# A change to a kernel

A Trainium2 kernel in raw Bass. Each change is traced through the code before it is run; then its result is given, and at the end why.

## The inputs

From the reference program:

~~~python
D_MODEL = 1024
BATCH = 1
SEQ = 256
DEPTH = 1
DEC_BATCH = 8
DEC_SEQ = 1
PAST_LEN = 2048
PAGE_SIZE = 128
CONV_DIM = D_MODEL
CONV_W = 3
HEAD_DIM = 64
N_HEADS = D_MODEL // HEAD_DIM
N_KV = max(N_HEADS // 8, 1)
GROUP = N_HEADS // N_KV
WINDOW = 128
ATTN_BLOCK = 128
ATTN_SCALE = HEAD_DIM ** -0.5
N_BUCKETS = 32
MAX_DISTANCE = 128
NEG_INF = -1e30
N_EXPERTS = 32
TOP_K = 4
D_EXPERT = D_MODEL
SWIGLU_ALPHA = 1.702
SWIGLU_LIMIT = 7.0
MOE_BLOCK = 128
EPS = 1e-5
IN_SPLITS = (CONV_DIM, CONV_DIM, CONV_DIM, N_HEADS * HEAD_DIM, N_KV * HEAD_DIM, N_KV * HEAD_DIM, D_MODEL, D_MODEL)
IN_DIM = sum(IN_SPLITS)
kernel_name = 'hybrid_shortconv_swa_moe_step'
_drawn_inputs = setup_inputs
def setup_inputs(seed: int = 0) -> dict:
    key = jax.random.key(seed)
    ks = jax.random.split(key, 24)
    def nrm(k, shape, s):
        return jax.random.normal(k, shape, jnp.float32) * s
    win_buf = min(WINDOW, PAST_LEN)
    return {
        'x_prompt': nrm(ks[0], (BATCH, SEQ, D_MODEL), 1.0),
        'x_sample': nrm(ks[1], (DEC_BATCH, DEC_SEQ, D_MODEL), 1.0),
        'state_conv': nrm(ks[2], (DEPTH, DEC_BATCH, CONV_W - 1, CONV_DIM), 1.0),
        'cache_k_win': nrm(ks[3], (DEPTH, DEC_BATCH, win_buf, N_KV, HEAD_DIM), 1.0),
        'cache_v_win': nrm(ks[4], (DEPTH, DEC_BATCH, win_buf, N_KV, HEAD_DIM), 1.0),
        'rel_bias': nrm(ks[5], (N_BUCKETS, N_HEADS), 0.5),
        'attn_norm_w': 1.0 + nrm(ks[6], (DEPTH, D_MODEL), 0.01),
        'w_in': nrm(ks[7], (DEPTH, D_MODEL, IN_DIM), D_MODEL ** -0.5),
        'conv_w': nrm(ks[8], (DEPTH, CONV_W, CONV_DIM), CONV_W ** -0.5),
        'q_norm_w': 1.0 + nrm(ks[9], (DEPTH, HEAD_DIM), 0.01),
        'k_norm_w': 1.0 + nrm(ks[10], (DEPTH, HEAD_DIM), 0.01),
        'sinks': nrm(ks[11], (DEPTH, N_HEADS), 0.5),
        'w_out': nrm(ks[12], (DEPTH, D_MODEL, D_MODEL), D_MODEL ** -0.5),
        'ffn_norm_w': 1.0 + nrm(ks[13], (DEPTH, D_MODEL), 0.01),
        'w_router': nrm(ks[14], (DEPTH, D_MODEL, N_EXPERTS), D_MODEL ** -0.5),
        'b_router': nrm(ks[15], (DEPTH, N_EXPERTS), 0.01),
        'w_up': nrm(ks[16], (DEPTH, N_EXPERTS, D_MODEL, 2 * D_EXPERT), D_MODEL ** -0.5),
        'b_up': nrm(ks[17], (DEPTH, N_EXPERTS, 2 * D_EXPERT), 0.01),
        'w_down': nrm(ks[18], (DEPTH, N_EXPERTS, D_EXPERT, D_MODEL), D_EXPERT ** -0.5),
        'b_down': nrm(ks[19], (DEPTH, N_EXPERTS, D_MODEL), 0.01),
    }
def setup_inputs(seed=0):
    import zlib
    import numpy as np
    out = dict(_drawn_inputs(seed))
    spreads = {}
    factors = {'q_norm_w': 8.0,
     'k_norm_w': 4.485,
     'sinks': 41.36,
     'b_up': 8.0,
     'b_down': 8.0,
     'b_router': 2.928}
    for name, (base, spread) in spreads.items():
        noise = np.random.default_rng([zlib.crc32(name.encode()), seed]).standard_normal(out[name].shape)
        drawn = base * np.exp(spread * noise) if base else spread * noise
        out[name] = __import__('jax').numpy.asarray(drawn.astype(out[name].dtype))
    for name, factor in factors.items():
        out[name] = (out[name] * factor).astype(out[name].dtype)
    return out
~~~

## The kernel

This version passes the check below. Parts that the changes do not touch are left out, as marked.

~~~python
from contextlib import ExitStack
import numpy as np
import concourse.bass as bass
from concourse import mybir
from concourse.alu_op_type import AluOpType as ALU
F32 = mybir.dt.float32
BF16 = mybir.dt.bfloat16
I32 = mybir.dt.int32
ACT = mybir.ActivationFunctionType
AX = mybir.AxisListType
D = 1024
SEQ, DEC = 256, 8
NT = SEQ + DEC
KT = D // 128
HD, NKV, GROUP = 64, 2, 8
# ... lines 16 to 19 left out
NE, TOPK = 32, 4
# ... lines 21 to 27 left out
PAIRS = NE // 2
# ... lines 29 to 32 left out
ROWS = 4
UP_CHUNKS, DOWN_CHUNKS = 4, 2
PAIR_CHUNKS = UP_CHUNKS + DOWN_CHUNKS
SINGLE = {10: 0, 11: 1}
FIRST_PLACE = {0: 0, 1: 1, 2: 2, 3: 3, 4: 4, 5: 5, 6: 6, 7: 7, 8: 0, 9: 1}
FIRST_ORDER = [0, 1, 11, 2, 3, 10, 7, 4, 5, 6, 8, 9]
MOVED_BEFORE = {10: 1, 12: 2, 13: 3}
HALF_FREED = FIRST_CHUNKS + 1
FREED = {j: HALF_FREED + n + 1 for n, j in enumerate(FIRST_PLACE)}
UNIT = [1, 2, 3, 0]
UNITS_KEPT = len(UNIT)
ODD, EVEN = 0, -PAIR_CHUNKS
assert 2 * PAIR_CHUNKS % UNITS_KEPT == 0
PAIRS2_TURNS = 2 * PAIR_CHUNKS // UNITS_KEPT
# ... lines 47 to 53 stand in the diff
def filled(c):
    return sum(32 * (n > 0) for n in range(c + 1) if place(n) == place(c))
def before(c, what="w"):
    r = RING.index((what, c)) - SLOTS
    return RING[r][1] + 1 if r >= 0 else 0
def slot(c, s):
    return 100 * c + s
XIN, BG, CG, QC, KC_, VC_, GC, GA = 0, 1024, 2048, 3072, 4096, 4224, 4352, 5376
C_ID, C_IOTA, C_SEL, C_BLK, C_TRI, C_ONE, C_BUCKET, C_N = 0, 128, 193, 227, 355, 483, 611, 739
V_ANORM, V_FNORM, V_CONV, V_QN, V_KN, V_N = 0, 8, 16, 40, 41, 42
def constants():
    c = np.zeros((128, C_N), np.float32)
    p = np.arange(128)
    c[:, C_ID:C_ID + 128] = np.eye(128)
# ... lines 68 to 73 left out
    far = exact + (np.log(np.maximum(rel, 1).astype(np.float32) / np.float32(exact))
                   / np.float32(np.log(MAXDIST / exact)) * np.float32(NBUCKET - exact)).astype(np.int32)
    bucket = np.where(rel < exact, rel, np.minimum(far, NBUCKET - 1))
    c[0:NBUCKET, C_BUCKET:C_BUCKET + 128] = bucket[None, :] == np.arange(NBUCKET)[:, None]
    c[:, C_SEL:C_SEL + NE + 2] = (p[:, None] % NE) == np.arange(NE + 2)[None, :] % NE
    return c
def tile_list():
    tiles = [("k", 0, 0, 0), ("v", 0, 1, 0)]
    groups = [("q", 0), ("q", 1), ("cg", 0), ("xin", 0), ("bg", 0), ("gc", 0),
              ("cg", 1), ("xin", 1), ("bg", 1), ("gc", 1), ("ga", 0), ("ga", 1)]
    for c, (kind, half) in enumerate(groups):
        tiles += [(kind, c + 1, j, 4 * half + j) for j in range(4)]
    return tiles
TILES = tile_list()
# ... lines 88 to 100 stand in the diff
    blocks = [(0, qi, kj) for qi in range(4) for kj in range(4) if qi + kj >= 3]
    if UNITS[u][0]:
        blocks += [(1, qi, kj) for qi in range(4) for kj in range(4) if qi + kj <= 3]
    return blocks
def prob_column(u, b, qi, kj):
    j = 4 * b + kj - 3 + qi if UNITS[u][0] else kj
    return slice(32 * j, 32 * j + 32)
def moves_of(u, queue):
    return (moves(u)[::2], moves(u)[1::2])[queue] if u else (moves(u), [])[queue]
MOVED, SYNC_MOVED = ([16 * sum(len(moves_of(v, q)) for v in range(u + 1)) for u in range(len(UNITS))] for q in range(2))
BIAS_MOVES = 12
SPLITS = 3
def plan():
    after = {n: [] for n in range(len(TILES))}
    after.update({slot(c, s): [] for c in SEVEN for s in range(7)})
    after[0].append(("rstd", 0))
    after[1].append(("vectors", 0))
    after[0].append(("square_in", 0))
    after[2] += [("square", 0), ("qknorm", 0), ("square_in", 1), ("bias_table", 0)]
    after[3].append(("square_in", 2))
    for j in range(1, 9, 2):
        after[j + 3] += [("squares", j), ("qknorm", j)]
        after[j + 4].append(("qknorm", j + 1))
        for d in (2, 3):
            if j + d < 9:
                after[j + 1 + d].append(("square_in", j + d))
    after[3].append(("v_rows", 0))
    after[5].append(("k_rows", 0))
    after[5].append(("state_cols", 0))
    after[7].append(("cache_cols", 0))
    for n, what in ((13, "s_scores"), (14, "s_exp"), (16, "s_norm"), (18, "s_turn"), (20, "s_values")):
        after[n].append((what, 0))
    for n, step in enumerate(SIDE_STEPS):
        after[step].append(("sides", n))
    for c in SEVEN:
        for n, step in enumerate(SUM_STEPS[c]):
            after[step].append(("sums", (c, n)))
    for n in after:
        for what in ("turn", "scores", "bias", "peak", "exp", "norm", "values"):
# ... lines 140 to 145 stand in the diff
    steps = [("anorm", 0), ("s_cols", 0)]
    for n in range(len(TILES)):
        c = TILES[n][1]
        if c not in SEVEN:
            steps.append(("tile", n))
            steps += after[n]
        elif TILES[n][2] == 0:
            for s in range(7):
                steps.append(("slot", (c, s)))
                steps += after[slot(c, s)]
    return steps
STEPS = plan()
V_TURNED, K_TURNED, CACHE_TURNED, QUERIES_MOVED, CONV_TURNED = 1, 2, 3, 4, 5
# ... lines 159 to 166 left out
FILLS_OF = {"slot": 0, "sides": 0, "sums": 0, "half": 0, "tile": 0, "square_in": 0, "split": 0, "qknorm": 0, "scores": 0, "bias": 0, "exp": 0, "norm": 0, "turn": 0, "peak": 0, "s_norm": 0, "s_exp": 0, "out": 0, "rms": 0,
# ... lines 168 to 170 left out
for _s in STEPS + BRANCH + [("x_turn", n) for n in range(4)]:
# ... lines 172 to 183 left out
BY_ACT = ("cg", "gc", "ga")
TILE_FULL, DVE_TILES, ACT_TILES = {}, {}, {}
FULL, DVE_READ, ACT_DONE, GATED, GATED_BEFORE, UNITS_BEFORE = {}, {}, {}, {}, {}, {}
LAST = SEVEN[-1]
def counts():
    full = d = a = g = units = 0
    for what, n in STEPS:
        if what == "scores" and UNITS[n][0]:
            units = n + 1
        elif what == "tile":
            DVE_TILES[n], ACT_TILES[n] = d, a
            full += 1
            TILE_FULL[n] = full
            if TILES[n][0] in BY_ACT:
                a += 1
            else:
                d += 1
            g += TILES[n][0] in ("gc", "ga")
# ... lines 202 to 217 stand in the diff
                if gated:
                    g += 1
                    GATED[c, name] = g
# ... lines 221 to 226 stand in the diff
after_seven = [seven_before(u) for u in range(len(UNITS))]
VECS = 4
class Count:
    def __init__(self, sem, base=0):
        self.sem, self.n = sem, base
    def next(self):
        self.n = self.n + 1
        return self.n
def build(nc, x_prompt, x_sample, state_conv, cache_k, cache_v, rel_bias, attn_norm_w, w_in, conv_w, q_norm_w,
          k_norm_w, sinks, w_out, ffn_norm_w, w_router, b_router, w_up, b_up, w_down, b_down, consts,
          y_prompt, y_sample, conv_prompt, k_prompt, v_prompt, conv_sample, k_sample, v_sample):
    with ExitStack() as ctx:
        def sb(name, shape, dt=F32):
# ... lines 240 to 274 left out
        cx = one.take(KT * (NT + 2)).rearrange("p (k n) -> p k n", k=KT)
# ... lines 276 to 283 left out
        probT = one.take(2048).rearrange("p (b h q) -> p b h q", b=2, h=8)
# ... lines 285 to 301 left out
        stage = [hn[:, 0, :], conv_row[:]]
# ... lines 303 to 375 left out
        pA = ctx.enter_context(nc.psum_tensor("pA", [128, 2048], F32))
        pB = ctx.enter_context(nc.psum_tensor("pB", [128, 2, 512], F32))
# ... lines 378 to 403 left out
        tile_full = sem("tile_full")
        tile_free_dve = sem("tile_free_dve")
        tile_free_act = sem("tile_free_act")
# ... lines 407 to 415 left out
        h_ready = sem("h_ready")
# ... lines 417 to 439 left out
        probT_ready = sem("probT_ready")
# ... lines 441 to 496 left out
        HALF = NT // 2
        K2 = KT // 2
        t1, r1, w_, c_, s_ = (b.rearrange("p (a n) -> p a n", a=2) for b in (tmp[:, 0, :], tmp[:, 1, :], rt[:], kT, vT))
        bank_x, bank_y = pB[:, 0, 0:NT], pB[:, 1, 0:NT]
        bank_u, bank_v = pA[:, 1024:1024 + NT], pA[:, 1536:1536 + NT]
        b11, b12 = hT[:, 0:K2, 0:HALF], hT[:, 0:K2, HALF:NT]
        b21, b22 = hT[:, K2:KT, 0:HALF], hT[:, K2:KT, HALF:NT]
        side1 = qT[:, 0:2, :].rearrange("p k n -> p (k n)").rearrange("p (k n) -> p k n", k=K2)
        side2 = qT[:, 2:4, :].rearrange("p k n -> p (k n)").rearrange("p (k n) -> p k n", k=K2)
        side4 = hn[:, 1, 256:256 + K2 * HALF].rearrange("p (k n) -> p k n", k=K2)
        side3 = [one.take(KT * NT // 4).rearrange("p (k n) -> p k n", k=K2), b12]
# ... lines 508 to 515 left out
        def pairs_of(b):
            return b.rearrange("p (a n) -> p a n", a=2)
        def quarter(tiles, c, name):
            n, m = int(name[1]) - 1, int(name[2]) - 1
            t = TILES[2 + 4 * (c - 1)][3] + 2 * n
            return tiles[:, t:t + 2, HALF * m:HALF * m + HALF]
# ... lines 522 to 526 left out
        def w_in_chunk(c):
# ... lines 528 to 531 left out
            kind, _, _, t = TILES[2 + 4 * (c - 1)]
# ... lines 533 to 543 left out
        def _(sp):
# ... lines 545 to 547 left out
            for n, (dst, src) in enumerate(w_in_chunk(0)):
# ... lines 549 to 553 left out
            for n, (dst, src) in enumerate(w_in_chunk(1)):
                sp.dma_start(dst, src).then_inc((q_half_loaded, ring_full[place(1)])[n // 2], 16)
            sp.dma_start(cst[:, C_ID + 128:], consts[:, C_ID + 128:]).then_inc(consts_loaded, 16)
            def move_blocks(u):
                sp.wait_ge(staging_cleared, 2)
                sp.wait_ge(prob_ready, u + 1)
                sp.wait_ge(probT_ready, u)
                for b, qi, kj in moves_of(u, 1):
                    dst = stage[b][32 * kj:32 * kj + 32].rearrange("p (h a c) -> p h a c", h=8, a=4)[:, :, qi]
# ... lines 563 to 590 left out
            def whole(b, i, turn):
                u = UNIT[turn % UNITS_KEPT]
                sp.dma_start(unit(u), rows_of(b, i)).then_inc(unit_full[u], 16)
            def half(b, i, turn, h):
                u = UNIT[turn % UNITS_KEPT]
                f = slice(SLOT * h, SLOT * h + SLOT)
                sp.dma_start(unit(u)[:, f], rows_of(b, i)[:, f]).then_inc((unit_half, unit_full)[h][u], 16)
            def early(b, i, turn, h, j, freed):
                u = UNIT[turn % UNITS_KEPT]
# ... lines 600 to 608 left out
            def pair(pairs2, odd, i):
                for b in range(PAIR_CHUNKS):
                    turn = (ODD if odd else EVEN) + b
                    sp.wait_ge(ring_free, 2 * PAIR_CHUNKS * pairs2 + (LOOP_FREED + turn - UNITS_KEPT + 1))
                    whole(b, i, turn)
# ... lines 614 to 657 left out
            for b in range(PAIR_CHUNKS):
                turn = PAIR_CHUNKS + b
                freed = turn - UNITS_KEPT
                for h in range(2):
                    j = 2 * freed + h
                    if j in EARLY:
                        early(b, 2, turn, h, j, PAIR1_FREED + j + 1)
# ... lines 665 to 671 left out
                    half(b, 2, turn, h)
# ... lines 673 to 675 left out
            for b in range(PAIR_CHUNKS):
                turn = 2 * PAIR_CHUNKS * (PAIRS // 2 - 1) + ODD + b
                sp.wait_ge(ring_free, LOOP_FREED + turn - UNITS_KEPT + 1)
                u = UNIT[turn % UNITS_KEPT]
                for h in range(2):
                    j = 2 * b + h
                    if j not in LAST_ROWS:
                        half(b, PAIRS - 1, turn, h)
                        continue
                    r = 0
                    for n, size in enumerate(LAST_ROWS[j]):
# ... lines 687 to 690 left out
            def store(fills):
                for k, (m, h) in enumerate(OUTPUTS):
# ... lines 693 to 723 left out
        def _(pool):
# ... lines 725 to 776 left out
            def move_blocks(u):
                pool.wait_ge(prob_ready, u + 1)
                if u:
                    pool.wait_ge(probT_ready, u)
                for b, qi, kj in moves_of(u, 0):
                    dst = stage[b][32 * kj:32 * kj + 32].rearrange("p (h a c) -> p h a c", h=8, a=4)[:, :, qi]
# ... lines 783 to 785 left out
            nc.gpsimd.memset(stage[0], 0.0).then_inc(staging_cleared, 1)
# ... lines 787 to 789 left out
            nc.gpsimd.memset(stage[1], 0.0).then_inc(staging_cleared, 1)
# ... lines 791 to 815 left out
        def _(act):
# ... lines 817 to 828 left out
            def raw_columns(h):
                act.wait_ge(x_halves, 2 * h + 2)
                for k in range(4):
                    o = 1024 + 512 * h + 128 * k
                    ins = nc.scalar.activation(xw[:, 4 * h + k, 128:256], pA[:, o:o + 128], ACT.Copy,
                                               scale=cols[:, V_ANORM + 4 * h + k:V_ANORM + 4 * h + k + 1])
                ins.then_inc(raw_act, 1)
# ... lines 836 to 847 left out
            for what, a in STEPS:
# ... lines 849 to 857 left out
                elif what == "tile":
                    kind, _, _, t = TILES[a]
                    if kind == "cg":
                        act.wait_ge(tile_full, TILE_FULL[a])
                        nc.scalar.activation(cx[:, t, 2:], pB[:, a % 2, 0:NT], ACT.Copy).then_inc(tile_free_act, 1)
                    elif kind in ("gc", "ga"):
                        act.wait_ge(tile_full, TILE_FULL[a])
                        if sigs >= 2:
                            act.wait_ge(sig_used, sigs - 1)
                        else:
                            act.wait_ge(qk_normed, 9)
                        nc.scalar.activation(tmp[:, sigs % 2, :], pB[:, a % 2, 0:NT],
                                             ACT.Sigmoid).then_inc(tile_free_act, 1)
                        sigs += 1
                elif what == "slot":
                    c, s = a
                    gated = (c, "c22") in ACT_DONE
                    if s == 0:
                        act.wait_ge(tile_full, FULL[c, 0])
                        if c - 1 in SEVEN:
                            act.wait_ge(tile_free_dve, DVE_READ[c - 1, "w"])
                        elif GATED_BEFORE[c]:
                            act.wait_ge(sig_used, GATED_BEFORE[c])
# ... lines 881 to 886 stand in the diff
                        if GATED_BEFORE[c]:
                            act.wait_ge(sig_used, GATED[c - 1, "c11"] if (c - 1, "c11") in GATED else GATED_BEFORE[c])
                        nc.scalar.activation(s_, pairs_of(bank_x), ACT.Sigmoid).then_inc(tile_free_act, 1)
                    elif s >= 4 and gated:
                        name, b = (("c22", c_), ("c12", w_), ("c21", r1))[s - 4]
                        act.wait_ge(tile_free_dve, DVE_READ[c, name])
                        nc.scalar.activation(b, b, ACT.Sigmoid).then_inc(tile_free_act, 1)
                elif what == "exp":
                    width = WIDTH[UNITS[a][0]]
                    act.wait_ge(prob_biased, a + 1)
                    for h in range(8):
                        nc.scalar.activation(prob[:, h, 0:width], prob[:, h, 0:width], ACT.Exp,
                                             bias=stat[:, 16 + h:17 + h], accum_out=stat[:, 24 + h:25 + h])
                    nc.scalar.activation(stat[:, 32:40], stat[:, 32:40], ACT.Exp).then_inc(exp_done, 1)
                elif what == "norm" and a:
                    width = WIDTH[UNITS[a][0]]
                    act.wait_ge(inverse_ready, a)
                    for h in range(8):
                        ins = nc.scalar.activation(prob[:, h, 0:width], prob[:, h, 0:width], ACT.Copy, scale=stat[:, 40 + h:41 + h])
                    ins.then_inc(prob_ready, 1)
                elif what == "split":
                    if a == 0:
                        act.wait_ge(bias_loaded, 16 * 8)
                        act.wait_ge(probT_ready, 3)
                    else:
                        act.wait_ge(bias_left, a)
                    nc.scalar.activation(up_parts[:, a], raw_up, ACT.Copy)
                    nc.scalar.activation(down_parts[a], raw_down, ACT.Copy).then_inc(bias_cast, 1)
# ... lines 915 to 921 left out
            for what, a in BRANCH:
                if what == "out":
# ... lines 924 to 930 left out
                    for h in ((0, 1) if a == 2 else (half,)):
# ... lines 932 to 934 left out
                        ins = nc.scalar.activation(hn[0:r, a, f], x[0:r, a, f], ACT.Square,
                                                   accum_out=stat[0:r, 2 * a + h:2 * a + h + 1])
                    if h == 1:
                        ins.then_inc(norm_sq, 1)
                elif what == "half":
# ... lines 940 to 942 left out
                    ins = nc.scalar.activation(hn[:, 1, f], x[:, 1, f], ACT.Square, accum_out=stat[:, 3 + a:4 + a])
                    if a == 1:
                        ins.then_inc(norm_sq, 1)
                elif what == "rms":
# ... lines 947 to 951 left out
                    nc.scalar.activation(hn[0:r, a, :], x[0:r, a, :], ACT.Copy,
                                         scale=stat[0:r, 12 + a:13 + a]).then_inc(hn_ready, 1)
            for n, a in enumerate((2, 0, 1)):
# ... lines 955 to 958 left out
            for n in (1, 3):
                act.wait_ge(first_full, n + 1)
                f = slice(256 * n, 256 * n + 256)
                nc.scalar.activation(xrow[:, f], first_xs(n), ACT.Copy).then_inc(first_rows_act, 1)
            def hn_split(n):
# ... lines 964 to 967 left out
                nc.scalar.activation(hn_two[:, 0], src, ACT.Copy).then_inc(hn_high, 1)
                act.wait_ge(hn_rest, n + 1)
                nc.scalar.activation(hn_two[:, 1], src, ACT.Copy).then_inc(hn_mid, 1)
                act.wait_ge(hn_low_ready, n + 1)
                nc.scalar.activation(src.bitcast(BF16), hn_two.rearrange("p c d -> p (c d)"), ACT.Copy).then_inc(hn_parts, 1)
            def pair(g, kind):
                turned = (early_aT if kind == "first" else aT).rearrange("p r s -> p (r s)")
                for e in range(2):
# ... lines 976 to 982 left out
                    if e == 0:
# ... lines 984 to 987 left out
                        nc.scalar.activation(turned, pA[:, 0:512], ACT.Copy).then_inc(aT_ready, 1)
# ... lines 989 to 991 left out
                nc.scalar.activation(turned, pA[:, 1024:1536], ACT.Copy).then_inc(aT_ready, 1)
                if kind == "whole":
                    act.wait_ge(down_done, 2 * g + 1)
                    nc.scalar.activation(y_pair[0:64, 0:512], pB[0:64, 0, :], ACT.Copy)
                    nc.scalar.activation(y_pair[64:128, 512:1024], pB[64:128, 0, :], ACT.Copy).then_inc(y_first, 1)
                    act.wait_ge(down_done, 2 * g + 2)
                    nc.scalar.activation(y_pair[64:128, 0:512], pB[64:128, 1, :], ACT.Copy).then_inc(y_ready, 1)
                    act.wait_ge(last_full, 2)
                    nc.scalar.activation(x[:, 1, 512:1024], pA[:, 1536:2048], ACT.Copy).then_inc(last_act, 1)
# ... lines 1001 to 1007 left out
                nc.scalar.activation(y_pair[0:64, 0:512], pB[0:64, 0, :], ACT.Copy)
                nc.scalar.activation(y_pair[0:64, 512:1024], pB[64:128, 0, :], ACT.Copy)
                act.wait_ge(down_done, 2 * g + 2)
                nc.scalar.activation(y_pair[64:128, 0:512], pB[0:64, 1, :], ACT.Copy).then_inc(y_ready, 1)
# ... lines 1012 to 1015 left out
                for h in range(2):
# ... lines 1017 to 1019 left out
                    nc.scalar.activation(y_parts[:, 0, f], y_pair[:, f], ACT.Copy, scale=gate_col).then_inc(y_high, 1)
                for h in range(2):
                    f = slice(512 * h, 512 * h + 512)
                    act.wait_ge(y_rest, 2 * g + (h + 1))
                    nc.scalar.activation(y_parts[:, 1, f], y_pair[:, f], ACT.Copy).then_inc(y_mid, 1)
# ... lines 1025 to 1036 left out
        def _(dve):
            V = nc.vector
            step = Count(dve_step)
            def link(ins):
                ins.then_inc(dve_step, 1)
                dve.wait_ge(dve_step, step.next())
# ... lines 1043 to 1050 left out
            V.memset(cx[:, :, 0:2], 0.0)
# ... lines 1052 to 1069 left out
            def finish(c, name):
                nonlocal freed
                kind = TILES[2 + 4 * (c - 1)][0]
                g = {"c11": s_, "c22": c_, "c12": w_, "c21": r1}[name]
                out = quarter(yc, c, name)
                dve.wait_ge(tile_free_act, ACT_DONE[c, name])
                if kind == "gc":
                    dve.wait_ge(tile_free_dve, DVE_READ[c, "r1"])
                    V.tensor_tensor(out, g, out, ALU.mult).then_inc(sig_used, 1)
                else:
                    dve.wait_ge(sig_used, freed)
                    dve.wait_ge(misc_free, misc.n)
                    link(V.tensor_tensor(g, g, quarter(ya, c, name), ALU.mult))
                    V.tensor_tensor(out, g, out, ALU.add).then_inc(sig_used, 1)
                freed += 1
# ... lines 1085 to 1093 stand in the diff
                if s == 0:
# ... lines 1095 to 1119 stand in the diff
                        times("c12", w_)
# ... lines 1121 to 1127 stand in the diff
                        finish(c, "c11")
                        if c == LAST:
                            finish(c, "c21")
            def add_weights(c, n):
                a11, a12, a21, a22 = weights(c)
                s1, s2, s3, s4 = weight_sums(c)
                done = 4 * SEVEN.index(c)
                if n == 0:
                    dve.wait_ge(*weights_loaded(c))
                    dve.wait_ge(ring_free, before(c, "s"))
                elif n == 1:
                    dve.wait_ge(sums_ready, done + 1)
                elif n == 3:
                    dve.wait_ge(sums_ready, done + 2)
                out, x0, x1, op = ((s1, a21, a22, ALU.add), (s2, s1, a11, ALU.subtract),
                                   (s3, a11, a21, ALU.subtract), (s4, a12, s2, ALU.subtract))[n]
                V.tensor_tensor(out, x0, x1, op).then_inc(sums_ready, 1)
            freed = 0
            for what, a in STEPS:
                if what == "slot":
# ... lines 1148 to 1150 left out
                elif what == "sides":
                    if a in (1, 3):
                        dve.wait_ge(h_ready, KT + (1 if a == 1 else 2))
                    side, x0, x1 = ((side1, b12, b11), (side2, b22, side1), (side3[0], b22, b12), (side4, b21, side2),
                                    (side3[1], b22, b12))[a]
                    V.tensor_tensor(side, x0, x1, ALU.subtract).then_inc(h_ready, 1)
# ... lines 1157 to 1159 left out
                elif what == "s_cols":
# ... lines 1161 to 1164 left out
                    ins = squared(1)
# ... lines 1166 to 1181 left out
                elif what == "tile":
                    kind, c, j, t = TILES[a]
                    src = pB[:, a % 2, 0:NT]
                    if j == 0 and (c - 1, "c21") in GATED:
                        finish(c - 1, "c21")
# ... lines 1187 to 1189 left out
                    if kind in ("k", "q", "v"):
                        dve.wait_ge(tile_full, TILE_FULL[a])
# ... lines 1192 to 1196 left out
                        if a == 0:
                            for k in range(KT):
                                V.tensor_tensor(hT[:, k, :], xw[:, k, :], rstd, ALU.mult).then_inc(h_ready, 1)
# ... lines 1200 to 1202 left out
                    elif kind == "xin":
                        dve.wait_ge(tile_full, TILE_FULL[a])
                        dve.wait_ge(tile_free_act, ACT_TILES[a])
                        V.tensor_tensor(cx[:, t, 2:], src, cx[:, t, 2:], ALU.mult).then_inc(tile_free_dve, 1)
                        dve.wait_ge(tile_free_dve, DVE_TILES[a] + 1)
                        w = [cols[:, V_CONV + 8 * j + t:V_CONV + 8 * j + t + 1] for j in range(3)]
                        taps = [cx[:, t, j:j + SEQ] for j in range(3)]
                        s_taps = [state_c[:, t, :, 0], state_c[:, t, :, 1], cx[:, t, 2 + SEQ:]]
# ... lines 1211 to 1221 left out
                    elif kind == "bg":
                        dve.wait_ge(tile_full, TILE_FULL[a])
                        V.tensor_tensor(yc[:, t, :], src, yc[:, t, :], ALU.mult).then_inc(tile_free_dve, 1)
                    elif kind == "gc":
                        dve.wait_ge(tile_free_act, ACT_TILES[a] + 1)
# ... lines 1227 to 1229 left out
                    elif kind == "ga":
                        dve.wait_ge(tile_free_act, ACT_TILES[a] + 1)
# ... lines 1232 to 1239 left out
                elif what == "squares":
# ... lines 1241 to 1243 left out
                    for h in range(2):
                        ins = V.tensor_scalar(squares[(a + 1) % 3][HD * h:HD * h + HD], b[HD - HD * h:2 * HD - HD * h, 0:NT],
                                              1.0 / HD, EPS, ALU.mult, ALU.add)
                    ins.then_inc(misc_free, 1)
                elif what == "qknorm":
# ... lines 1249 to 1252 left out
                    ins = V.scalar_tensor_tensor(out=dst, in0=dst, scalar=cols[:, w:w + 1], in1=rt_,
                                                 op0=ALU.mult, op1=ALU.mult)
                    if a == 0:
                        link(ins)
                        ins = V.tensor_copy(kR[:], kT[:, 0:SEQ][:, ::-1])
                    ins.then_inc(qk_normed, 1)
# ... lines 1259 to 1280 left out
                elif what == "bias":
                    q, t0 = UNITS[a]
# ... lines 1283 to 1290 left out
                    for kv in range(NKV):
                        ins = V.scalar_tensor_tensor(
# ... lines 1293 to 1296 left out
                    link(ins)
                elif what == "peak":
                    q, t0 = UNITS[a]
# ... lines 1300 to 1303 left out
                    m = stat[:, 16:24].rearrange("p (a b) -> p a b", a=2)
                    link(V.tensor_tensor(m, m, s, ALU.max))
                    link(V.tensor_scalar(stat[:, 16:24], stat[:, 16:24], -1.0, None, ALU.mult))
                    V.tensor_tensor(stat[:, 32:40].rearrange("p (a b) -> p a b", a=2), m, s,
                                    ALU.add).then_inc(prob_biased, 1)
                elif what == "norm":
                    width = WIDTH[UNITS[a][0]]
                    dve.wait_ge(exp_done, a + 1)
                    link(V.tensor_tensor(stat[:, 24:32], stat[:, 24:32], stat[:, 32:40], ALU.add))
                    if a:
                        V.reciprocal(stat[:, 40:48], stat[:, 24:32]).then_inc(inverse_ready, 1)
                        continue
                    link(V.reciprocal(stat[:, 40:48], stat[:, 24:32]))
                    for h in range(8):
# ... lines 1318 to 1330 stand in the diff
                    dst = ya[:].rearrange("p (kv j) n -> p kv j n", kv=NKV)
                    V.tensor_copy(dst[:, :, t0 // 2:t0 // 2 + 2, 128 * q:128 * q + 128],
                                  b.rearrange("p (kv j n) -> p kv j n", kv=NKV, j=2)).then_inc(misc_free, 1)
                elif what == "s_scores":
                    dve.wait_ge(s_table_loaded, 16 * 8)
                    for kv in range(NKV):
                        V.scalar_tensor_tensor(out=s_prob[:, kv], in0=misc_bank()[:, 0:2 * WIN].rearrange("p (m s) -> p m s", m=2),
                                               scalar=HD ** -0.5,
                                               in1=s_table[:, kv, 0:WIN].unsqueeze(1).to_broadcast([128, 2, WIN]),
                                               op0=ALU.mult, op1=ALU.add).then_inc(misc_free, 1)
                    dve.wait_ge(misc_free, misc.n)
                    m = stat[:, 48:52].rearrange("p (kv m) -> p kv m", kv=NKV)
                    sinks_ = s_table[:, :, WIN:WIN + 1].to_broadcast([128, NKV, 2])
                    link(V.tensor_reduce(stat[:, 48:52], s_prob.rearrange("p kv m s -> p (kv m) s"), AX.X, ALU.max))
# ... lines 1345 to 1356 left out
                elif what == "s_values":
                    b = misc_bank()
                    for kv in range(NKV):
                        src = b[HD * kv:HD * kv + HD, 0:64].rearrange("p (n j o) -> p o j n", j=4, o=2)
                        for odd in range(2):
                            ins = V.tensor_copy(ya[HD * odd:HD * odd + HD, 4 * kv:4 * kv + 4, SEQ:], src[:, odd])
                    ins.then_inc(misc_free, 1)
# ... lines 1364 to 1367 left out
                elif what == "conv_rows":
                    V.transpose(conv_blocks.rearrange("p (t r) -> p t r", r=32),
                                cx[:, :, SEQ - 22:SEQ + 2 + DEC]).then_inc(blocks_turned, 1)
            V.tensor_copy(count_w.rearrange("p a n -> p (a n)"), cst[:, C_TRI:C_TRI + 256])
            dve.wait_ge(wr_loaded, 32)
            for k in range(KT):
                ins = V.tensor_scalar(w_router_sb[:, k, :], w_router_sb[:, k, :],
                                      cols[:, V_FNORM + k:V_FNORM + k + 1], None, ALU.mult)
            ins.then_inc(wr_ready, 1)
# ... lines 1377 to 1384 left out
            for what, a in BRANCH:
                if what == "out":
                    a, half = a
                    r = TOK[a][1]
                    for h in ((0, 1) if a == 2 else (half,)):
# ... lines 1390 to 1399 left out
                        for j in range(4):
                            ins = V.tensor_tensor(xs, pB[32 * j:32 * j + DEC, h, :], xs, ALU.add)
                            if j < 3:
                                link(ins)
                        ins.then_inc(x_added, 1)
                elif what == "rms":
# ... lines 1406 to 1408 left out
                    s1 = stat[0:r, 2 * a + 1:2 * a + 2]
                    if a == 1:
                        s1 = stat[:, 5:6]
                        link(V.tensor_reduce(s1, stat[:, 2:5], AX.X, ALU.add))
                    else:
                        link(V.tensor_tensor(s1, s1, stat[0:r, 2 * a:2 * a + 1], ALU.add))
                    V.tensor_scalar(stat[0:r, 8 + a:9 + a], s1, 1.0 / D, EPS, ALU.mult, ALU.add).then_inc(norm_in, 1)
# ... lines 1416 to 1441 left out
                elif what == "count":
# ... lines 1443 to 1449 left out
                    if a == 0:
# ... lines 1451 to 1453 left out
                        for j in range(3):
                            ins = V.tensor_scalar(s_pos[32 * j:32 * j + DEC, 0:NE], t32[0:DEC, 2, :], -1.0, None, ALU.add)
                        link(ins)
# ... lines 1457 to 1506 left out
            for n, a in enumerate((2, 0, 1)):
# ... lines 1508 to 1521 left out
            step0 = step.n
            LINKS = 4
            def pair(g, i, kind):
# ... lines 1525 to 1527 left out
                def link(ins):
                    nonlocal n
                    n += 1
                    ins.then_inc(dve_step, 1)
# ... lines 1532 to 1683 left out
        def _(pe):
# ... lines 1685 to 1690 left out
                return pe.matmul(out, w, m, start=start, stop=stop, skip_group_check=True)
            def tr(out, src):
                return pe.transpose(out, src, ident[0:src.shape[0], 0:src.shape[0]])
            def columns(n, src, b):
                m, k0, nk = COLS[n]
                r = TOK[m][1]
                mms = [tr(b[:, r * k:r * k + r], src[0:r, m, 128 * (k0 + k):128 * (k0 + k) + 128]) for k in range(nk)]
                mms[-1].then_inc(misc_full, 1)
                return mms[0]
            def keep_busy(w, m, n):
                for _ in range(n):
                    matmul(pB[:, 0, 0:m.shape[1]], w, m)
            def product(c, s):
# ... lines 1704 to 1710 stand in the diff
                if s == 0:
                    pe.wait_ge(ring_full[place(c)], filled(c))
                    if opening:
                        pe.wait_ge(tile_free_dve, DVE_TILES[last - 1] + 1)
                    elif (c - 1, "c11") in ACT_DONE:
                        pe.wait_ge(tile_free_act, ACT_DONE[c - 1, "c11"])
                    else:
                        pe.wait_ge(tile_free_dve, DVE_READ[c - 1, "c11"])
                elif s == 1:
                    pe.wait_ge(sums_ready, 4 * SEVEN.index(c) + 2)
                    pe.wait_ge(h_ready, KT + 2)
                    if opening:
                        pe.wait_ge(tile_free_dve, DVE_TILES[last] + 1)
                    else:
                        pe.wait_ge(tile_free_dve, DVE_READ[c - 1, "w"])
                elif s == 2:
                    pe.wait_ge(tile_free_act, ACT_DONE[c, "t1"])
                elif s == 3:
# ... lines 1729 to 1738 stand in the diff
                    if not opening:
                        pe.wait_ge(tile_free_dve, DVE_READ[c - 1, "c12"])
                elif s == 6:
                    pe.wait_ge(h_ready, KT + 4)
                    pe.wait_ge(tile_free_dve, DVE_READ[c, "c22"])
                for n in range(2):
                    for k in range(K2):
                        mm = matmul(b[:, HALF * n:HALF * n + HALF], w[:, k, 128 * n:128 * n + 128], m[:, k, :],
                                    start=(first and n == k == 0), stop=(k == K2 - 1))
                        if s == n == k == 0:
                            mm.then_inc(ring_free, 1)
                mm.then_inc(tile_full, 1)
            pe.wait_ge(warm_ready, 1)
            keep_busy(zeros[:, 0:128], zeros, 12)
            pe.wait_ge(ident_loaded, 16)
            pe.wait_ge(anorm_loaded, 16)
            for what, a in STEPS:
# ... lines 1756 to 1769 left out
                elif what == "rstd":
                    b = misc_bank()
                    pe.wait_ge(norm_inv, 1)
                    for m, (t0, r) in enumerate(TOK):
# ... lines 1774 to 1781 left out
                elif what == "tile":
                    kind, c, j, t = TILES[a]
# ... lines 1784 to 1787 left out
                    if j < 2 and c - 1 in SEVEN:
                        name = ("c11", "w")[j]
                        if (c - 1, name) in ACT_DONE:
                            pe.wait_ge(tile_free_act, ACT_DONE[c - 1, name])
                        else:
                            pe.wait_ge(tile_free_dve, DVE_READ[c - 1, name])
                    elif a >= 2:
                        if TILES[a - 2][0] in ("cg", "gc", "ga"):
                            pe.wait_ge(tile_free_act, ACT_TILES[a - 2] + 1)
                        else:
                            pe.wait_ge(tile_free_dve, DVE_TILES[a - 2] + 1)
                    for k in range(KT):
# ... lines 1800 to 1807 left out
                        if c == 1 and j == 0:
                            pe.wait_ge(h_ready, k + 1)
# ... lines 1810 to 1825 left out
                    mm.then_inc(tile_full, 1)
                elif what == "slot":
# ... lines 1828 to 1844 left out
                elif what == "scores":
                    q, t0 = UNITS[a]
# ... lines 1847 to 1850 left out
                    if after_seven[a]:
                        pe.wait_ge(tile_free_dve, DVE_READ[after_seven[a], "c21"])
# ... lines 1853 to 1864 left out
                elif what == "values":
                    q, t0 = UNITS[a]
                    o = misc_bank()
                    pe.wait_ge(probT_ready, a + 1)
                    pe.wait_ge(v_moved, 16 * 16)
                    for kv in range(NKV):
                        for b in range(q + 1):
                            for odd in range(2):
                                mm = matmul(o[HD * odd:HD * odd + HD, 256 * kv:256 * kv + 256],
                                            v_row[:, b + 1 - q, HD * kv:HD * kv + HD],
                                            probT[:, b, 4 * kv + odd:4 * kv + 4:2, :],
# ... lines 1876 to 1904 left out
            pe.wait_ge(probT_ready, len(UNITS))
            pe.wait_ge(tile_free_act, ACT_DONE[LAST, "c11"])
            def out_part(a, n, k0, k1):
# ... lines 1908 to 1910 left out
                for k in range(k0, k1):
                    if a == n == 0 and k == KT - 2:
                        pe.wait_ge(sig_used, GATED[LAST, "c21"])
                    elif a == n == 0 and k == KT - 4:
                        pe.wait_ge(sig_used, GATED[LAST, "c11"])
# ... lines 1916 to 1930 left out
            for what, a in BRANCH:
                if what == "out":
# ... lines 1933 to 1935 left out
                    if a == 2:
                        for ch in (W_IN_CHUNKS, W_IN_CHUNKS + 1):
                            pe.wait_ge(ring_full[place(ch)], filled(ch))
                        for k0 in (0, 4):
                            pe.wait_ge(sig_used, GATED[LAST, "c12"] if k0 else GATED[LAST - 1, "c21"])
# ... lines 1941 to 2057 left out
            def pair(g, pairs2, odd, kind, halves=False, pair1=False, pair2=False, left_over=None):
# ... lines 2059 to 2064 left out
                def loaded(j, whole=False):
# ... lines 2066 to 2069 left out
                    turn = (ODD if odd else EVEN) + b
                    u = UNIT[turn % UNITS_KEPT]
# ... lines 2072 to 2076 left out
                    elif (last or halves) and h == 0:
                        n = 1 + len(HALF_PAIRS) * PAIR_CHUNKS // UNITS_KEPT if last else 1
                        at_ = turn if last else PAIR_CHUNKS * (g - 1) + b
                        pe.wait_ge(unit_half[u], 16 * (n + at_ // UNITS_KEPT))
                    elif last or halves or h == 0:
                        pe.wait_ge(unit_full[u], 16 * PAIRS2_TURNS * pairs2 + 16 * (turn // UNITS_KEPT + 1))
# ... lines 2083 to 2175 left out
                def gate_turn(b, freed=False):
                    pe.wait_ge(gpick_ready, g + 1)
                    for m, (t0, r) in enumerate(TOK):
# ... lines 2179 to 2203 left out
                def own_scatters(k):
                    for n, (m, h) in enumerate(OUTPUTS):
# ... lines 2206 to 2370 left out
def kernel(**inputs):
# ... lines 2372 to 2375 left out
    for name in _INS:
# ... lines 2377 to 2379 left out
        args.append(ap[0] if name in _BY_LAYER else ap)
    arrays["in_consts"] = constants()
    args.append(nc.dram_tensor("in_consts", (128, C_N), F32, kind="ExternalInput").ap())
    for n, shape in enumerate(_OUTS):
        args.append(nc.dram_tensor(f"out_{n}", shape, F32, kind="ExternalOutput").ap())
# ... lines 2385 to 2387 left out
~~~

## The check

Each version is built for the chip and then run in the instruction-level simulator with its race detector on. The run must end, and the outputs must be finite and agree with the reference within bounds. A version can fail by a data race, a semaphore race, a deadlock, NaN or inf, wrong values, a read of memory that it has not written, or a refusal by the build. The simulator fills memory that was never written with NaN and refuses most reads of bytes that still belong to an earlier tile.

## Change 1, to the kernel above

~~~diff
--- before.py
+++ after.py
@@ -47,7 +47,7 @@
 HALF_PAIRS = (1, 2)
 PAIR1_FREED = HALF_FREED + len(FIRST_PLACE)
 LOOP_FREED = PAIR1_FREED + 2 * PAIR_CHUNKS - PAIR_CHUNKS
-SEVEN = (6, 9, 10, 11, 12)
+SEVEN = (6, 7, 9, 10, 11, 12)
 RING = [(what, c) for c in range(FIRST_CHUNKS) for what in (("w", "s") if c in SEVEN else ("w",))]
 def place(c, what="w"):
     return (RING.index((what, c)) - len(RING)) % SLOTS
@@ -88,13 +88,18 @@
 CHUNK_COL = {"q": QC, "cg": CG, "xin": XIN, "bg": BG, "gc": GC, "ga": GA}
 UNITS = [(0, 0), (1, 0), (1, 4), (0, 4)]
 WIDTH = [WIN, WIN + 32]
-UNIT_STEPS = [(11, 12, 12, 13, 13, 18, 19), (18, 18, 19, 20, 21, 27, 28),
-              (26, 27, 28, 29, 30, slot(9, 2), slot(9, 4)),
+UNIT_STEPS = [(11, 12, 12, 13, 13, 18, 19),
+              (18, 18, 19, 19, 20, slot(6, 5), slot(7, 3)),
+              (slot(7, 0), slot(7, 0), slot(7, 1), slot(7, 2), 30, slot(9, 2), slot(9, 4)),
               (slot(9, 3), slot(9, 4), slot(9, 5), slot(10, 0), slot(10, 2), slot(10, 6), slot(11, 1))]
+SECOND_TURNS = (slot(7, 0), slot(9, 3))
 SPLIT_STEPS = [slot(9, 4), slot(9, 6), slot(10, 1)]
 CONV_STEP = slot(10, 1)
 SIDE_STEPS = [20, 21, slot(6, 2), slot(6, 3), 33]
-SUM_STEPS = {6: (19, 20, slot(6, 0), slot(6, 1)), 9: (slot(6, 5), 26, 26, 28), 10: (29, 29, 30, 31),
+SUM_STEPS = {6: (19, 20, slot(6, 0), slot(6, 1)),
+             7: (slot(6, 4), slot(6, 6), slot(7, 2), slot(7, 3)),
+             9: (slot(7, 5), slot(7, 6), 30, 31),
+             10: (30, 31, 32, slot(9, 0)),
              11: (slot(10, 0), slot(10, 1), slot(10, 3), slot(10, 4)),
              12: (slot(11, 2), slot(11, 3), slot(12, 1), slot(12, 2))}
 def moves(u):
@@ -140,6 +145,8 @@
             for u, at in enumerate(UNIT_STEPS):
                 if at[("scores", "bias", "peak", "exp", "norm", "turn", "values").index(what)] == n:
                     after[n].append((what, u))
+    for n, step in enumerate(SECOND_TURNS):
+        after[step].append(("turn", len(UNITS) + 1 + n))
     after[CONV_STEP].append(("conv_rows", 0))
     for n in range(SPLITS):
         after[SPLIT_STEPS[n]].append(("split", n))
@@ -202,16 +209,17 @@
         elif what == "slot" and n[1] == 0:
             c = n[0]
             GATED_BEFORE[c] = g
-            gated = TILES[2 + 4 * (c - 1)][0] != "bg"
+            kind = TILES[2 + 4 * (c - 1)][0]
+            gated = kind in ("gc", "ga")
             for s in range(7):
                 full += 1
                 FULL[c, s] = full
             for name in ("r1", "c11", "w", "c22", "c12", "c21"):
-                if name != "c11" or not gated:
+                if name != "c11" or kind == "bg":
                     d += 1
                     DVE_READ[c, name] = d
             for name in ("t1", "c11", "c22", "c12", "c21"):
-                if name == "t1" or gated:
+                if name == "t1" or gated or name == "c11" and kind == "cg":
                     a += 1
                     ACT_DONE[c, name] = a
             for name in ("c22", "c12", "c11", "c21"):
@@ -221,6 +229,7 @@
         elif what == "slot" and n[1] == 4:
             UNITS_BEFORE[n[0]] = units
 counts()
+AFTER_XIN = [c for c in SEVEN if STEPS.index(("slot", (c, 0))) > STEPS.index(("sides", 4))]
 def seven_before(u):
     chunks = [n[0] for what, n in STEPS[:STEPS.index(("scores", u))] if what == "slot" and n[1] == 6]
     return chunks[-1] if chunks and UNITS[u][0] else 0
@@ -881,6 +890,9 @@
                         else:
                             act.wait_ge(qk_normed, KT + 1)
                         nc.scalar.activation(t1, pairs_of(bank_x), ACT.Copy).then_inc(tile_free_act, 1)
+                    elif s == 2 and (c, "c11") in ACT_DONE and not gated:
+                        act.wait_ge(tile_full, FULL[c, 2])
+                        nc.scalar.activation(quarter(cx[:, :, 2:], c, "c11"), pairs_of(bank_x), ACT.Copy).then_inc(tile_free_act, 1)
                     elif s == 2 and gated:
                         act.wait_ge(tile_full, FULL[c, 2])
                         act.wait_ge(tile_free_dve, DVE_READ[c, "r1"])
@@ -1085,9 +1097,14 @@
                 assert freed == GATED[c, name]
             def seven(c, s):
                 gated = (c, "c22") in ACT_DONE
+                plain = TILES[2 + 4 * (c - 1)][0] == "cg"
                 def read(name, out, a, b):
                     V.tensor_tensor(out, a, pairs_of(b), ALU.add).then_inc(tile_free_dve, 1)
+                def place_of(name, g):
+                    return quarter(cx[:, :, 2:], c, name) if plain else g
                 def times(name, g):
+                    if plain:
+                        return
                     dve.wait_ge(tile_free_dve, DVE_READ[c, name])
                     out = quarter(yc, c, name)
                     link(V.tensor_tensor(out, g, out, ALU.mult))
@@ -1095,25 +1112,25 @@
                     if (c - 1, "c21") in GATED:
                         finish(c - 1, "c21")
                     return
-                if s != 2 or not gated:
+                if s != 2 or not (gated or plain):
                     dve.wait_ge(tile_full, FULL[c, s])
                 if s == 1:
                     dve.wait_ge(tile_free_act, ACT_DONE[c, "t1"])
                     if (c - 1, "c21") in GATED:
                         dve.wait_ge(sig_used, GATED[c - 1, "c21"])
                     read("r1", r1, t1, bank_y)
-                elif s == 2 and not gated:
+                elif s == 2 and not (gated or plain):
                     out = quarter(yc, c, "c11")
                     V.tensor_tensor(out, pairs_of(bank_x), out, ALU.mult).then_inc(tile_free_dve, 1)
                 elif s == 3:
                     read("w", w_, t1, bank_y)
                 elif s == 4:
                     dve.wait_ge(tile_free_dve, DVE_READ[c, "w"])
-                    read("c22", c_, w_, bank_u)
+                    read("c22", place_of("c22", c_), w_, bank_u)
                     if not gated:
                         times("c22", c_)
                 elif s == 5:
-                    read("c12", w_, w_, bank_v)
+                    read("c12", place_of("c12", w_), w_, bank_v)
                     if gated:
                         finish(c, "c22")
                     else:
@@ -1121,7 +1138,7 @@
                 elif s == 6:
                     if gated:
                         finish(c, "c12")
-                    read("c21", r1, r1, bank_u)
+                    read("c21", place_of("c21", r1), r1, bank_u)
                     if not gated:
                         times("c21", r1)
                     else:
@@ -1318,13 +1335,15 @@
                         ins = V.tensor_scalar(prob[:, h, 0:width], prob[:, h, 0:width], stat[:, 40 + h:41 + h], None,
                                               ALU.mult)
                     ins.then_inc(prob_ready, 1)
-                elif what == "turn":
+                elif what == "turn" and a < len(UNITS):
                     dve.wait_ge(prob_moved, MOVED[a])
                     if SYNC_MOVED[a]:
                         dve.wait_ge(moved_by_sync, SYNC_MOVED[a])
-                    for b in range(UNITS[a][0] + 1):
-                        ins = V.transpose(probT[:, b].rearrange("p h q -> p (h q)"), stage[b])
-                    ins.then_inc(probT_ready, 1)
+                    ins = V.transpose(probT[:, 0].rearrange("p h q -> p (h q)"), stage[0])
+                    if UNITS[a][0] == 0:
+                        ins.then_inc(probT_ready, 1)
+                elif what == "turn":
+                    V.transpose(probT[:, 1].rearrange("p h q -> p (h q)"), stage[1]).then_inc(probT_ready, 1)
                 elif what == "values":
                     q, t0 = UNITS[a]
                     b = misc_bank()
@@ -1704,7 +1723,7 @@
                 a11, a12, a21, a22 = weights(c)
                 s1, s2, s3, s4 = weight_sums(c)
                 w, m, b, first = ((a11, b11, bank_x, True), (s2, side2, bank_y, True), (a12, b21, bank_x, False),
-                                  (s1, side1, bank_y, False), (s3, side3[c > SEVEN[0]], bank_u, True), (s4, b22, bank_v, True),
+                                  (s1, side1, bank_y, False), (s3, side3[c in AFTER_XIN], bank_u, True), (s4, b22, bank_v, True),
                                   (a22, side4, bank_u, False))[s]
                 opening = c - 1 not in SEVEN
                 last = 2 + 4 * (c - 1) - 1
@@ -1729,10 +1748,10 @@
                     pe.wait_ge(tile_free_dve, DVE_READ[c, "r1"])
                 elif s == 4:
                     pe.wait_ge(sums_ready, 4 * SEVEN.index(c) + 3)
-                    pe.wait_ge(h_ready, KT + (3 if c == SEVEN[0] else 5))
-                    if opening:
+                    pe.wait_ge(h_ready, KT + (5 if c in AFTER_XIN else 3))
+                    if UNITS_BEFORE[c]:
                         pe.wait_ge(prob_biased, UNITS_BEFORE[c])
-                    else:
+                    if not opening:
                         pe.wait_ge(tile_free_dve, DVE_READ[c - 1, "c21"])
                 elif s == 5:
                     pe.wait_ge(sums_ready, 4 * SEVEN.index(c) + 4)
~~~

### Trace

1. Hunks, in order.
 - `SEVEN` gains 7. This changes `RING`, `place`, `before` and `filled`.
 - `UNIT_STEPS`, new `SECOND_TURNS` and `SUM_STEPS` move attention steps and weight sums.
 - `plan` appends `("turn", 5)` and `("turn", 6)`.
 - `counts` treats a "cg" chunk as ungated, with c11 read by ACT (`tile_free_act`) and the other four quarters by DVE (`tile_free_dve`).
 - `AFTER_XIN` selects `side3`.
 - ACT gains an s == 2 branch writing `cx` from `bank_x`.
 - `seven` gains `plain`, writing c22, c12 and c21 into `cx`.
 - The turn is split: `probT[:, 0]` first, `probT[:, 1]` later, with `probT_ready`.
 - `product` changes its `side3`, `h_ready` and `prob_biased` waits at s == 4.

2. Which steps vanish? Chunk 7 is the second "cg" group, tiles 26 to 29, with t = 4 to 7. Those tiles are no longer emitted, so anything left in `after[26..29]` would be lost. `UNIT_STEPS` now uses 11 to 20, 30 and slots. `SUM_STEPS` uses 19, 20, 30 to 32 and slots. `SIDE_STEPS` ends at 33. No printed step remains at 26 to 29.

3. Ring. `FIRST_CHUNKS` and `SLOTS` are left out. Two w_out chunks follow 13 w_in chunks, which gives `FIRST_CHUNKS` 15, and `SLOTS` is taken as 6. The indices are then w6=6, s6=7, w7=8, s7=9, w8=10, w9=11, s9=12, w10=13, s10=14, up to w14=20. `before` gives s7 index 3 (chunk 3, so 4), s9 index 6 (7), s10 index 8 (8), s11 index 10 (9), s12 index 12 (10). The sum (10,0) runs at step 30, in chunk 8, after chunk 8's first matmul can lift `ring_free` to 8. Each needed chunk starts before the wait, so no cycle arises. The last eight entries are w10 to w14 with their sums, as before, so the hand-over to the expert rows keeps its slots.

4. SP holds `MOVED_BEFORE = {10: 1, 12: 2, 13: 3}`. Chunk 10's load follows the moves of unit 1, which need `prob_ready` 2 (norm at step 20) and `probT_ready` 1. Chunk 12's load follows the moves of unit 2: `prob_ready` 3 (norm at step 30) and `probT_ready` 2 (second turn at slot(7,0)). Its sums start at slot(11,2). Chunk 13's load needs `prob_ready` 4 (slot(10,2)) and `probT_ready` 3 (slot(9,3)). No load that an earlier step needs stands behind those waits.

5. Sums order. Chunks 9 and 10 now interleave: (9,0)=9, (9,1)=10, (9,2)=11, (10,0)=12, (9,3)=13, (10,1)=14, (10,2)=15, (10,3)=16. Is `sums_ready` ≥ 12 at product(9,5) too early? s4 of chunk 9 is increment 13, so that wait by itself does not cover it.

6. Another wait covers it. Product(9,0) is opening, with last = 33, and waits `tile_free_dve, DVE_TILES[last - 1] + 1`, the DVE read of tile 32. DVE issues that after (9,3) at step 31. Product(9,4) also waits `h_ready` KT+5, from sides 4 at step 33. The Trainium skill's PSUM page calls the VectorE queue strict FIFO and says an engine-attached update fires on completion; the VectorE page's DRAIN section says the next op does not start until the pipe empties, while warning of same-engine reads. The reader here is PE, behind a later DVE instruction's semaphore, as with the kernel's loops whose last `ins` alone increments. The early count is harmless.

7. The other sums. (10,1) waits 13 and (10,0) is 12. (10,3) waits 14, which is (10,1). Product(10,1) waits 14, (10,4) waits 15 and (10,5) waits 16, all right. Chunk 7: (7,0)=5 at slot(6,4), (7,1)=6 at slot(6,6), (7,2)=7 at slot(7,2), (7,3)=8 at slot(7,3). Product(7,1) needs 6, (7,4) needs 7 and (7,5) needs 8. Each stands earlier on DVE.

8. Banks into chunk 7. Product(7,0) is not opening and waits `ACT_DONE[6,"c11"]` for `bank_x`. s == 1 waits `DVE_READ[6,"w"]` for `bank_y`, s == 4 `DVE_READ[6,"c21"]` for `bank_u`, and s == 5 `DVE_READ[6,"c12"]` for `bank_v`. Scores 2 run after slot(7,0); `after_seven[2]` is 6, giving `DVE_READ[6,"c21"]`. `UNITS_BEFORE[7]` is 3, so s == 4 waits `prob_biased` 3, raised by peak 2 after slot(7,1). PE does not owe DVE anything later than product(7,1) for that, so it closes without a cycle.

9. Banks out of chunk 7. Tile 30 uses pB bank 0 and waits `ACT_DONE[7,"c11"]`. Tile 31 uses bank 1 and waits `DVE_READ[7,"w"]`. Product(9,4) overwrites `bank_u` with no explicit `DVE_READ[7,"c21"]`; the wait for tile 32 on the same `tile_free_dve` count is higher and covers it.

10. Temporaries. ACT's t1 for chunk 7 waits `DVE_READ[6,"w"]`. DVE at slot(7,0) finishes c21 of chunk 6, which reads r1; at s == 1 it waits `GATED[6,"c21"]` before rewriting r1. w_ was finished at slot(6,6). The chunk 7 counts follow code order: ACT t1, c11; DVE r1, w, c22, c12, c21.

11. New `cx` writes. `quarter(cx[:, :, 2:], 7, name)` takes t = 4 + 2n and 132 columns, matching `pairs_of` of 264. Bank half n holds output tile n. c22 = w + bank_u, c12 = w + bank_v and c21 = r1 + bank_u are the formulas chunk 9 uses. A PSUM input with an SBUF input is legal on DVE, and ACT Copy from PSUM into SBUF is legal.

12. Who orders the reads of `cx` in chunk 8? Tile 30 waits `ACT_TILES[30]`, which counts c11. It also reads c12, a DVE write, and no `tile_free_dve` wait stands directly before. Is that the stale same-engine read that the VectorE page warns of? After c12 at slot(7,5) come (9,0), then at slot(7,6) c21 and (9,1). (9,1) waits `sums_ready` 9, raised by (9,0), which follows c12. So c12 is complete before tile 30. Its own `DVE_TILES[a] + 1` wait then covers c21 before tile 32.

13. Turns. `probT_ready` becomes 1 at unit 0, 2 at `("turn", 5)` in slot(7,0), 3 at `("turn", 6)` in slot(9,3), 4 at unit 3 in slot(10,6). Values 1 at slot(7,3) waits 2 and values 2 at slot(9,4) waits 3. Moves of the next unit wait for the second turn, so `stage[1]` is not overwritten early. The DVE waits on both move queues at the first turn precede the second. Values 0 ended at step 19, before `probT[:, 0]` is rewritten; values 1 ends before slot(9,2). `split` waits 3 at slot(9,4), after slot(9,3).

14. Does turn 5 stand behind something circular? Within slot(7,0) DVE runs bias 2 first, which needs scores 2 on PE, issued before values 1. Moves of unit 1 need only `probT_ready` 1. It closes.

15. `side3`. `AFTER_XIN` is 9 to 12, so chunk 7 uses `side3[0]` with KT+3. `side3[1]` overwrites b12 only after tile 33. What shares the arena with `side3[0]` is not printed, and its life now runs to slot(7,4).

16. Weighing. No fault follows from the printed lines. The riskiest new access is tile 30's read of c12 in `cx`, closed by (9,1)'s wait `sums_ready, done + 1`. Next is product(9,5), closed by the waits for tile 32 and for `h_ready` KT+5. What remains is in unprinted arena and score lines. The forecast is a pass.

Verdict before the run: it passes the check (chance of passing: 80 in 100).

### Result

The version passed the check.

## Why change 1 passed

A near version deadlocked:

~~~text
DeadlockException: Deadlock detected!
simulate(): machine quiescent with 13 timeline(s) still parked — deadlock:
  Core 0: PE waits for DVE, DVE waits for PE.
  The program has branches, so an instruction said to be still to come may never run.
  Core 0: PE is stuck at I-3064 (EventSemaphore, just before kernel.py:1709): h_ready (Sem161) is 12 and must be >= 13. DVE I-1595 (TensorTensor, kernel.py:1172) would add 1, but comes 48 instructions after I-1519, where DVE is stuck.
  Core 0: DVE is stuck at I-1519 (EventSemaphore, just before kernel.py:1101): tile_full (Sem149) is 33 and must be >= 34. PE I-3072 (Matmult, kernel.py:1709) would add 1, but comes 8 instructions after I-30
~~~

From that version to this one:

~~~diff
--- before.py
+++ after.py
@@ -230,4 +230,5 @@
             UNITS_BEFORE[n[0]] = units
 counts()
+AFTER_XIN = [c for c in SEVEN if STEPS.index(("slot", (c, 0))) > STEPS.index(("sides", 4))]
 def seven_before(u):
     chunks = [n[0] for what, n in STEPS[:STEPS.index(("scores", u))] if what == "slot" and n[1] == 6]
@@ -1723,5 +1724,5 @@
                 s1, s2, s3, s4 = weight_sums(c)
                 w, m, b, first = ((a11, b11, bank_x, True), (s2, side2, bank_y, True), (a12, b21, bank_x, False),
-                                  (s1, side1, bank_y, False), (s3, side3[c > SEVEN[0]], bank_u, True), (s4, b22, bank_v, True),
+                                  (s1, side1, bank_y, False), (s3, side3[c in AFTER_XIN], bank_u, True), (s4, b22, bank_v, True),
                                   (a22, side4, bank_u, False))[s]
                 opening = c - 1 not in SEVEN
@@ -1748,5 +1749,5 @@
                 elif s == 4:
                     pe.wait_ge(sums_ready, 4 * SEVEN.index(c) + 3)
-                    pe.wait_ge(h_ready, KT + (3 if c == SEVEN[0] else 5))
+                    pe.wait_ge(h_ready, KT + (5 if c in AFTER_XIN else 3))
                     if UNITS_BEFORE[c]:
                         pe.wait_ge(prob_biased, UNITS_BEFORE[c])
~~~

Putting 7 in `SEVEN` creates a second product chunk that runs before `("sides", 4)`. That side stands at step 33, the last tile of chunk 8. It writes `side3[1]`, which is `b12`, part of `hT`, so it must follow chunk 8's tiles. In the kernel before the change, `c > SEVEN[0]` selected only 9 to 12, all after step 33, so the test was sound there. `AFTER_XIN` asks about step order instead: 6 and 7 keep `side3[0]` and `KT + 3` = 11, while 9 to 12 take `side3[1]` and 13.

The near version still used `KT + (3 if c == SEVEN[0] else 5)`, so product(7,4) waited for 13. The message shows PE with `h_ready` at 12, needing 13. DVE was waiting for `tile_full` 34, which is `FULL[7, 4]`: 22 tiles, 7 slots of chunk 6, and the fifth slot of chunk 7. PE raises it only after the matmuls behind its blocked wait, and DVE raises the thirteenth `h_ready` only 48 instructions later. The deciding rule comes from the code and the message: a wait must not need an increment that its own engine's later work gates. The `side3[c in AFTER_XIN]` line also keeps product(7,4) off a buffer not yet holding its side; what the near version would compute with only that line wrong was not run.

On a chip. No chip run of this version is shown, and a pass in the simulator leaves that open.

The trace in hindsight. The forecast was right. Step 1 is false in one count: in a "cg" chunk `counts` gives DVE five reads, r1, w, c22, c12 and c21, and only three of these are quarters, not "the other four quarters"; step 10 lists them rightly, and nothing in the verdict rests on the slip. Step 15 decided the case, with "chunk 7 uses `side3[0]` with KT+3", but it did not work out that 13 there would deadlock, and step 16 ranked the read of c12 in `cx` and product(9,5) as riskier. Step 3 rested on guessed `FIRST_CHUNKS` 15 and `SLOTS` 6; with those its indices 6 to 20 and its `before` values recount. Step 4 rested on partly left-out load code. The early count of step 5 (12 where s4 of chunk 9 is 13) is real and is covered as step 6 says. The pass settles step 15's doubt about the arena behind `side3[0]` only for this simulator run.

To carry over. When a member is added to an ordered list such as `SEVEN`, check every test against its first element, here `c > SEVEN[0]`, for what it really stood for, and compare each selected wait with the step that raises it.
